# A change to a kernel

A Trainium2 kernel in Tile. Each change is traced through the code before it is run; then its result is given, and at the end why.

## The inputs

From the reference program:

~~~python
D_MODEL = 1024
BATCH = 1
SEQ = 512
DEPTH = 1
GRID_W = 64
CTX_LEN = 256
N_FOURIER_GROUPS = 4
FOURIER_GROUP_W = 128
FOURIER_W = N_FOURIER_GROUPS * FOURIER_GROUP_W
N_HEADS = 8
QK_NOPE = 64
QK_ROPE = 32
HEAD_QK = QK_NOPE + QK_ROPE
V_DIM = 64
Q_LORA = 256
KV_LORA = 128
MLA_W = N_HEADS * V_DIM
N_BRANCH = 2
D_FF = 4 * D_MODEL
D_IN = FOURIER_W + Q_LORA + KV_LORA + QK_ROPE + N_BRANCH * D_MODEL
ROPE_THETA = 10000.0
Q_BLOCK = 128
EPS = 1e-6
D_MIX = D_MODEL
D_CONV = D_MIX // 2
D_MLSTM = D_MIX - D_CONV
N_HEADS_2 = 4
HEAD_DIM = D_MLSTM // N_HEADS_2
CONV_WIDTH = 31
QK_CONV_WIDTH = 4
CHUNK = 128
N_GROUPS = 4
EXPERTS_PER_GROUP = 8
N_EXPERTS = N_GROUPS * EXPERTS_PER_GROUP
TOP_K = 2
D_EXPERT = D_MODEL // 2
MOE_BLOCK = 256
F_BIAS_LO = 3.0
F_BIAS_HI = 6.0
D_IN_2 = 2 * D_CONV + 4 * D_MLSTM + 2 * N_HEADS_2
_drawn_inputs = setup_inputs
def setup_inputs(seed=0):
    out = dict(first_inputs(seed))
    for name, value in second_inputs(seed + 1).items():
        if name != "x":
            out[name + "_2"] = value
    return out
def setup_inputs(seed=0):
    import zlib
    import numpy as np
    out = dict(_drawn_inputs(seed))
    spreads = {}
    factors = {'ctx': 3.928,
     'norm1_g': 4.459,
     'b_gate': 8.0,
     'q_norm_g': 8.0,
     'kv_norm_g': 8.0,
     'q_gain': 8.0,
     'k_gain': 8.0,
     'conv_b_2': 3.221,
     'conv_ln_g_2': 4.904,
     'conv_ln_b_2': 4.77,
     'qk_conv_b_2': 5.825,
     'mlstm_norm_g_2': 3.062,
     'norm_ffn_g_2': 2.908,
     'router_group_b_2': 8.0,
     'router_expert_b_2': 5.622,
     'final_norm_g_2': 2.806}
    for name, (base, spread) in spreads.items():
        noise = np.random.default_rng([zlib.crc32(name.encode()), seed]).standard_normal(out[name].shape)
        drawn = base * np.exp(spread * noise) if base else spread * noise
        out[name] = __import__('jax').numpy.asarray(drawn.astype(out[name].dtype))
    for name, factor in factors.items():
        out[name] = (out[name] * factor).astype(out[name].dtype)
    return out
~~~

## The kernel

This version passes the check below. Parts that the changes do not touch are left out, as marked.

~~~python
import math
from contextlib import ExitStack, contextmanager
import numpy as np
import concourse.bass as bass
import concourse.tile as tile
from concourse import mybir
from concourse._compat import with_exitstack
F32 = mybir.dt.float32
F32R = mybir.dt.float32r
BF = mybir.dt.bfloat16
I32 = mybir.dt.int32
AF = mybir.ActivationFunctionType
OP = mybir.AluOpType
AX = mybir.AxisListType
PSUM = bass.MemoryType.PSUM
DRAM = bass.MemoryType.DRAM
D = 1024
S = 512
NCTX = 256
KC = D // 128
NH = 8
HQK = 96
HID = 4096
NE = 32
FIX = 3
EPS = 1e-6
# ... lines 27 to 63 left out
def _rope():
    rows = S // 64
    row = np.repeat(np.arange(rows, dtype=np.float32), 64)
# ... lines 67 to 74 left out
VEC = {}
# ... lines 76 to 82 left out
ROW = {}
# ... lines 84 to 86 left out
    ROW[_name] = (_n, _n + _w)
    _n += _w
NROW = _n
def lay_out(p):
# ... lines 91 to 107 left out
    def unit(d):
# ... lines 109 to 121 left out
        if k == "dftg":
            n = np.arange(128)[:, None]
            half = (1 - 2 * (n % 2)) / math.sqrt(S)
# ... lines 125 to 153 left out
    def put(n, b):
        lo, hi = VEC[n]
# ... lines 156 to 177 left out
    put("conv_w", a["conv_w_2"][0].reshape(31, 4, 128).transpose(2, 1, 0))
    put("qk_w", a["qk_conv_w_2"][0].reshape(4, 8, 128).transpose(2, 1, 0))
    row = np.concatenate([
# ... lines 181 to 184 left out
    def tk(t):
        return t.reshape(4, 128, 32).transpose(1, 0, 2)
    rope = np.stack([tk(cos), tk(ssin)], axis=1)
    i = np.arange(128)
    cst = np.zeros((128, 5, 128), f)
    cst[:, 0] = np.eye(128)
    cst[:, 1] = i[:, None] <= i[None, :]
    cst[:, 2] = np.where(i[:, None] > i[None, :], 1e30, 0.0)
    cst[:, 3] = i[None, :]
    cst[:, 4, 0:32] = 32 - i[:32]
    cst[:, 4, 32:36] = 4 - i[:4]
# ... lines 196 to 210 stand in the diff
    nc = tc.nc
    act, dve, pool, pe = nc.scalar, nc.vector, nc.gpsimd, nc.tensor
    dbg = dbg or {}
    guards = {}
    def opened(name, **kw):
        g = tc.tile_pool(name=name, bufs=1, reuse_waits="tile", **kw)
        p = g.__enter__()
        guards[name] = g
        return p
    def closed(*names):
        for n in names:
            guards.pop(n).__exit__(None, None, None)
    ctx.callback(lambda: closed(*reversed(list(guards))))
    cp = opened("const")
    ws = opened("wst")
    wh = opened("whl")
    banks = {"p": opened("ps", space=PSUM), "mm": 4}
# ... lines 228 to 233 stand in the diff
        if len(shape) == 3:
            t = t.rearrange("p (a b) -> p a b", a=shape[1])
        elif len(shape) == 4:
            t = t.rearrange("p (a b c) -> p a b c", a=shape[1], b=shape[2])
        return t
    def pbig(*shape):
        return shaped(banks["p"].tile([128, 1024], F32, tag="big", name="big", bufs=2), shape or (128, 1024))
    def pmm(*shape):
        return shaped(banks["p"].tile([128, 512], F32, tag="mm", name="mm", bufs=banks["mm"]), shape or (128, 512))
    def pside():
        if banks["mm"] == 4:
            return pmm()
        return banks["p"].tile([128, 512], F32, tag="side", name="side", bufs=4 - banks["mm"])
    vec = cp.tile([128, NVEC], F32, name="vec")
    cst = cp.tile([128, 5, 128], F32, name="cst")
    cv = cp.tile([128, 2, 8], F32, name="cv")
    rowa = cp.tile([128, ROW["rb"][1]], F32, name="rowa")
    ident = cst[:, 0]
    ones = cp.tile([128, 128], F32, name="ones")
    cmat = cp.tile([128, KC, 32], F32, name="cmat")
    def V(n, j=0, p=128):
        lo, hi = VEC[n]
        return vec[:p, lo + j:lo + j + 1]
    def VV(n, a=0, b=None):
        lo, hi = VEC[n]
        return vec[:, lo + a:(hi if b is None else lo + b)]
# ... lines 260 to 269 left out
    class Stream:
        WB = 3
        LA = 2
        def __init__(self):
            self.first = 1 << 30
            self.items = []
            self.tiles = {}
            self.issued = [0, 0]
            self.keep = []
# ... lines 279 to 286 left out
        def add(self, src, what=None):
            self.items.append(src)
            return len(self.items) - 1
        def slot(self, i):
# ... lines 291 to 299 stand in the diff
        def issue(self, upto, queue=nc.sync):
            if self.order is None and upto >= self.first:
                upto = min(upto, self.first + 6 * FIX - 3)
            x = int(upto >= self.first)
            while self.issued[x] <= min(upto, (self.first, len(self.items))[x] - 1):
                i = self.issued[x]
                t = self.slot(i)
                src = self.items[i]
                if type(src) is tuple:
                    n, e, h = src
                    src = {"g": egv, "u": euv, "d": edv}[n]
                    src = src[e] if e < FIX else src[bass.ds(self.nth(e), 1)].rearrange("o p n -> (o p) n")
                    src = src[:, 2048 * h:2048 * h + 2048]
                dst = t
                if len(src.shape) == 3:
                    dst = t.rearrange("p (a b) -> p a b", a=src.shape[1])
                d = queue.dma_start(dst, src)
                if x:
                    n = 6 if len(self.items) - i > 24 else 2
                    if i - n in self.loads:
                        after(d, self.loads[i - n])
                    self.loads[i] = d
                self.tiles[i] = t
                self.issued[x] += 1
        def nth(self, e):
            if e not in self.reg:
                self.reg[e] = nc.values_load(self.order[0:1, e:e + 1], engines=[mybir.EngineType.SP], min_val=0,
# ... lines 327 to 338 stand in the diff
        def prep(self, u):
            while self.prepped <= min(u, len(units) - 1):
                k = self.prepped
                if units[k][0] in ("kvb", "qb"):
# ... lines 343 to 347 left out
                act.copy(h[:, :n], w)
                eng = pool if units[k] in ON_POOL else dve
                eng.tensor_tensor(l[:, :n], w, h[:, :n].bitcast(F32), op=OP.subtract)
                self.hl[k] = (h, l)
                self.prepped += 1
        def unit(self, *d):
            assert units[self.ui] == d, (units[self.ui], d)
# ... lines 355 to 357 left out
        def held(self, h, l, *d):
            k = self.ui
            assert units[k] == d and self.prepped == k, (units[k], d)
            n = self.width(d)
            w = self.block(self.ub[k // 2])[:, (k % 2) * 1024:(k % 2) * 1024 + n]
            act.copy(h, w)
            dve.tensor_tensor(l, w, h.bitcast(F32), op=OP.subtract)
            self.prepped += 1
            self.ui += 1
    st = Stream()
    ada_ap = io["ada_w"].rearrange("(k p) n -> k p n", p=128)
    nw = io["wd"].shape[0]
    wd = io["wd"].rearrange("n p a b -> n p (a b)")
    ada0 = io["ada0"].rearrange("c p k s n -> c p (k s n)")
# ... lines 372 to 376 left out
    for i in range(2, nw):
        if i == 10:
            for part in (1, 2):
                for k in range(KC):
                    ada_blk[part, k] = st.add(ada_ap[k][:, 2048 * part - 2048:2048 * part])
# ... lines 382 to 404 stand in the diff
                eblk[n, e, h] = st.add((n, e, h))
    def mm3(o, lh, ll, rh, rl, start, stop):
        pe.matmul(o, lh, rh, start=start, stop=False)
        pe.matmul(o, lh, rl, start=False, stop=False)
        pe.matmul(o, ll, rh, start=False, stop=stop)
    def sub(o, a, h):
        dve.tensor_tensor(o, a, h.bitcast(F32), op=OP.subtract)
    NEWT = 1597463007.0
    def rsqrt(pool_, v, n, p=128):
        s = pool_.tile([128, 3, n], F32, name="nwt", tag=f"nwt{n}", bufs=2)
        y, t, w = (s[:p, i] for i in range(3))
        c = 3.0 / 8
        dve.tensor_scalar(y.bitcast(I32), v.bitcast(I32), -0.5, NEWT, op0=OP.mult, op1=OP.add)
        dve.tensor_tensor(t, y, y, op=OP.mult)
        dve.tensor_tensor(t, t, v, op=OP.mult)
        dve.scalar_tensor_tensor(w, t, -10.0 / 3, t, op0=OP.add, op1=OP.mult)
        dve.scalar_tensor_tensor(y, w, 5.0, y, op0=OP.add, op1=OP.mult)
        dve.tensor_tensor(t, y, y, op=OP.mult)
        dve.scalar_tensor_tensor(w, t, -0.5 * c ** 3, v, op0=OP.mult, op1=OP.mult)
        dve.scalar_tensor_tensor(y, w, 1.5 * c, y, op0=OP.add, op1=OP.mult)
        return y
# ... lines 426 to 428 left out
    HX = opened("hx", side="right")
    R1 = opened("r1", side="right")
    st.start = R1
# ... lines 432 to 446 left out
    pool.dma_start(rowa, bass.AP(tensor=io["row"].tensor, offset=io["row"].offset, ap=[[0, 128], [1, ROW["rb"][1]]]))
    mod = cp.tile([128, 2, 48], F32, name="mod")
    class Ada:
# ... lines 450 to 457 left out
        def finish(self, pl):
# ... lines 459 to 463 left out
            lo = 16 * self.part
# ... lines 465 to 508 left out
    def modulated(k, *parts):
        w = []
        for s in parts:
            lo, n, hH, hL = ((0, 512, hxH, hxL), (512, 256, hcH, hcL))[s]
# ... lines 513 to 544 left out
    st.LA = 0
# ... lines 546 to 614 left out
    st.LA = 2
# ... lines 616 to 851 left out
    def head_T(h):
        qT = AT.tile([HQK, 2, 512], F32R, name="qT", tag="qT", bufs=2)
        kT = AT.tile([HQK, 2, 768], F32R, name="kT", tag="kT", bufs=2)
        for dst, src, n0, n, g in ((qT, qtok, 0, 4, "qg"), (kT, ktok, 0, 4, "kg"), (kT, ktok, 4, 2, "kg")):
# ... lines 856 to 859 left out
            gv = qgs[0:HQK] if g == "qg" else V(g, 0, HQK)
# ... lines 861 to 952 left out
                    x = AT.tile([128, 512], F32, name="xk", tag="xk", bufs=2)
# ... lines 954 to 976 left out
    drain(lift("wo", attH, attL, ya))
# ... lines 978 to 990 left out
    scratch = rstd
# ... lines 992 to 1005 left out
        v = pl.tile([128, 4], F32, name="rv", tag="rv", bufs=2)
# ... lines 1007 to 1126 left out
    pool.dma_start(bv, bass.AP(tensor=io["row"].tensor, offset=io["row"].offset + ROW["bv"][0], ap=[[0, 128], [1, 512]]))
# ... lines 1128 to 1134 left out
    def conv_tasks(c):
        pacc = RC.tile([128, 512], F32, name="pacc", tag="pacc", bufs=2)
        lo = VEC["conv_w"][0] + 31 * c
# ... lines 1138 to 1159 left out
    def qk_tasks(m, xp):
        def fin(a):
# ... lines 1162 to 1185 left out
    for m in range(4):
        pa = projected("a", m)
        run(PER)
        pg = projected("g", m)
        g = LM.tile([128, 512], F32, name="sq", tag="sq", bufs=2)
        act.activation(g, pg, AF.Sigmoid, bias=V("b_in", 4 + m))
# ... lines 1192 to 1272 left out
    def head(h):
# ... lines 1274 to 1280 left out
        wo = (0, 512, 896, 1152)
# ... lines 1282 to 1352 left out
        act.activation(enm, enm, AF.Exp, scale=-1.0)
# ... lines 1354 to 1396 left out
    WE = opened("we", side="right")
    st.keep += [WE.tile([128, 2048], F32, name=f"we{i}") for i in range(7)]
    st.issue(st.first + 6)
    RE = opened("re", side="right")
    h3 = [RE.tile([128, D], F32, name=f"h3{i}") for i in range(4)]
    oh = RE.tile([128, 2, 4, 32], F32, name="oh")
    gate = RE.tile([128, 2, 4], F32, name="gate")
    pos = RE.tile([128, 2, 4], F32, name="pos")
    code = RE.tile([128, 8, 8, 32], BF, name="code")
    codef = RE.tile([128, 8, 8, FIX], BF, name="codef")
    RQ = opened("rq", side="right")
    gB = RQ.tile([128, 1024], F32, name="gB")
    nc.sync.dma_start(gB, bass.AP(tensor=io["row"].tensor, offset=io["row"].offset + ROW["ffn"][0], ap=[[0, 128], [1, D]]))
# ... lines 1410 to 1420 left out
    x3w = []
# ... lines 1422 to 1432 left out
    for m in range(KC):
        next(g)
        if m == 3:
            st.issue(st.first + 9)
# ... lines 1437 to 1443 left out
    q = RQ.tile([128, 16, 4], F32, name="q")
    big = RQ.tile([128, 4, 4, 32], F32, name="rbig")
# ... lines 1446 to 1452 left out
    v3 = RQ.tile([128, 4], F32, name="v3")
    dve.tensor_scalar(v3, psq, 1.0 / D, EPS, op0=OP.mult, op1=OP.add)
    rs3 = rsqrt(RQ, v3, 4)
    for j in range(2):
        act.copy(lgs[64 * j:64 * j + 36], pl[64 * j:64 * j + 36])
    plg = pmm(128, 4, 36)
# ... lines 1459 to 1469 stand in the diff
    es = LE.tile([128, 512], F32, name="es")
    lg = RQ.tile([128, 4, 36], F32, name="lg")
    dve.tensor_tensor(lg, plg, rs3[:, :, None].to_broadcast([128, 4, 36]), op=OP.mult)
    dve.tensor_tensor(lg, lg, rowa[:, None, ROW["rb"][0]:ROW["rb"][1]].to_broadcast([128, 4, 36]), op=OP.add)
    def first_max(o, v, m, wrow, n, test):
        s = q[:, 15]
        dve.tensor_tensor(o, v, m[:, :, None].to_broadcast([128, 4, n]), op=OP.is_ge)
        dve.tensor_tensor(o, o, wrow[:, None, :].to_broadcast([128, 4, n]), op=OP.mult)
        dve.tensor_reduce(s, o, AX.X, OP.max)
        dve.tensor_tensor(o, o, s[:, :, None].to_broadcast([128, 4, n]), op=test)
    gl = lg[:, :, 0:4]
    el = lg[:, :, 4:36]
    w32, w4, pcol = cst[:, 4, 0:32], cst[:, 4, 32:36], cst[:, 4, 36:37]
    gm, se, m1, m2, g1_, g2_ = (q[:, j] for j in range(6))
    og = RQ.tile([128, 3, 4, 4], F32, name="og")
    dve.tensor_reduce(gm, gl, AX.X, OP.max)
    first_max(og[:, 2], gl, gm, w4, 4, OP.is_lt)
    em = big[:, 0]
    dve.scalar_tensor_tensor(
        em.rearrange("p i (a b) -> p i a b", a=4), og[:, 2, :, :, None].to_broadcast([128, 4, 4, 8]), -1e30,
        el.rearrange("p i (a b) -> p i a b", a=4), op0=OP.mult, op1=OP.add)
    dve.tensor_reduce(m1, em, AX.X, OP.max)
    first_max(oh[:, 0], em, m1, w32, 32, OP.is_equal)
    dve.scalar_tensor_tensor(em, oh[:, 0], -2e30, em, op0=OP.mult, op1=OP.add)
    dve.tensor_reduce(m2, em, AX.X, OP.max)
    first_max(oh[:, 1], em, m2, w32, 32, OP.is_equal)
    ob = RQ.tile([128, 4, 32], BF, name="ob")
# ... lines 1497 to 1501 left out
    oh8 = oh.rearrange("p z i e -> p (z i) e")
# ... lines 1503 to 1505 left out
    def fill_place(c, o, n):
        pool.tensor_tensor(c[:, :, 0], o, cst[:, 4, 39:47, None].to_broadcast([128, 8, n]), op=OP.mult)
        pool.tensor_tensor(c[:, :, 1], o, pcol[:, :, None].to_broadcast([128, 8, n]), op=OP.mult)
    def fill_parts(c, o, n):
        for k in range(6):
            pool.tensor_tensor(c[:, :, 2 + k], o, part[:, k // 3, k % 3, :, None].to_broadcast([128, 8, n]), op=OP.mult)
    fill_place(codef, oh8[:, :, 0:FIX], FIX)
    for z in range(2):
        dve.tensor_tensor(big[:, 1 + z], oh[:, z], pp, op=OP.mult)
    dve.tensor_reduce(pos, big[:, 1:3], AX.X, OP.add)
    NONE = 2048
# ... lines 1517 to 1579 stand in the diff
    dve.tensor_reduce(se, og[:, 1], AX.X, OP.add)
    dve.tensor_tensor(g1_, m2, m1, op=OP.subtract)
    ahold = act.activation(g2_, g1_, AF.Exp)
# ... lines 1583 to 1585 left out
    vals = RQ.tile([128, 2, 2, 4], F32, name="vals")
    dve.tensor_copy(vals[:, 0], rs3[:, None, :].to_broadcast([128, 2, 4]))
    dve.tensor_copy(vals[:, 1], gate)
    v8 = vals.rearrange("p v z i -> p v (z i)")
    part = RE.tile([128, 2, 3, 8], BF, name="part")
    rest = RQ.tile([128, 2, 8], F32, name="rest")
    dve.tensor_copy(part[:, :, 0], v8)
    dve.tensor_tensor(rest, v8, part[:, :, 0], op=OP.subtract)
    dve.tensor_copy(part[:, :, 1], rest)
    dve.tensor_tensor(part[:, :, 2], rest, part[:, :, 1], op=OP.subtract)
# ... lines 1596 to 1603 stand in the diff
    if "oh" in dbg:
        out_dbg("gate", gate)
        out_dbg("oh", oh)
    if stop == "R":
        return
    closed("rq")
    eunits = [(n, e, h, j) for e, ns in eorder for h in range(2) for j in range(2) for n in ns]
    nu = [0]
    last_of = {}
# ... lines 1613 to 1625 stand in the diff
            q += 1
    def eunit():
        fill()
# ... lines 1629 to 1693 stand in the diff
        dve.tensor_tensor(k4[:, 0], key[0:32], id32, op=OP.mult)
        dve.tensor_reduce(kc[:, 0:1], k4[:, 0], AX.X, OP.add)
        dve.tensor_scalar(k4[:, 1], key[0:32], kc[:, 0:1], None, op0=OP.is_gt)
        dve.tensor_reduce(kc[:, 1:2], k4[:, 1], AX.X, OP.add)
        dve.tensor_scalar(k4[:, 2], id32, kc[:, 1:2], None, op0=OP.mult)
        dve.tensor_scalar(k4[:, 3], cst[0:32, 3, 0:32], kc[:, 1:2], None, op0=OP.is_equal)
# ... lines 1700 to 1703 left out
        order = RE.tile([1, 32], I32, name="order")
        dve.tensor_copy(order, prk[0:1, 32:64])
        st.order = order
        dve.tensor_tensor(ohr, oh8, prk[:, None, 0:32].to_broadcast([128, 8, 32]), op=OP.mult)
        dve.tensor_reduce(rk, ohr, AX.X, OP.add)
        dve.tensor_tensor(ohr, cst[:, 3, None, 0:32].to_broadcast([128, 8, 32]), rk[:, :, None].to_broadcast([128, 8, 32]),
# ... lines 1710 to 1725 stand in the diff
                ws_ = eunit(), eunit()
# ... lines 1727 to 1733 stand in the diff
            return
        pg, pu = pmm(), pmm()
        for kk in range(4):
            if i == 0:
                next(ranks, None)
            ws_ = eunit(), eunit()
# ... lines 1740 to 1849 stand in the diff
def kernel(**inputs):
    import concourse.bacc as _bacc
    from concourse.bass_utils import run_bass_kernel_spmd as _run
    nc = _bacc.Bacc("TRN2", target_bir_lowering=False, num_devices=1)
    arrays, io = {}, {}
    for name, a in lay_out(inputs).items():
        a = np.ascontiguousarray(a)
        arrays[f"in_{name}_dram"] = a
        io[name] = nc.dram_tensor(f"in_{name}_dram", a.shape, mybir.dt.from_np(a.dtype), kind="ExternalInput").ap()
    out = nc.dram_tensor("out_0_dram", _OUT[0], mybir.dt.from_np(np.dtype(_OUT[1])), kind="ExternalOutput").ap()
    with tile.TileContext(nc, schedule_with_timeline_sim=True) as tc:
        mixer_kernel(tc, io, out)
    r = _run(nc, [arrays], core_ids=[0])
    return r.results[0]["out_0_dram"]
~~~

## The check

Each version is built for the chip and then run in the instruction-level simulator with its race detector on. The run must end, and the outputs must be finite and agree with the reference within bounds. A version can fail by a data race, a semaphore race, a deadlock, NaN or inf, wrong values, a read of memory that it has not written, or a refusal by the build. The simulator fills memory that was never written with NaN and refuses most reads of bytes that still belong to an earlier tile. Tile gives a tile its slot at its first write; tiles of one tag take their slots in the order in which the code first writes them, while other ready work may be reordered; a deadlock over slots is found when the kernel is built. The race detector takes semaphore waits and drains, with what follows from them, as order. Queue order serves between TensorE's matmuls and transposes, except in the row-tile case below; on another engine it does not order a compute instruction's write after an earlier compute instruction's read, whatever the distance. It also counts as data races, when nothing orders them, two engines on one PSUM bank and 32-partition quadrant, reads included; two matmuls from different row tiles of one tiling mode into one bank and quadrant; and two Pool instructions in which different Q7 cores both read or both write the same 16 partitions, the cores being counted from each operand's start partition. A wait on an engine's compute instruction covers its earlier compute instructions. Most reads of SBUF or PSUM bytes last written under another tensor's name are refused, padding included.

## Change 1, to the kernel above

~~~diff
--- before.py
+++ after.py
@@ -196,15 +196,18 @@
     cst[:, 4, 36] = i
     for r in range(2):
         cst[r::32, 4, 37 + r] = 1.0
-    cst[:, 4, 39:47] = 128 * (i[:8] % 4 - 16)
+    cst[:, 4, 39:47] = 128 * (i[:8] - 16)
+    cst[:, 4, 112] = i // 32
     cst[:, 4, 48:80] = 31 - i[:32] + 1e5 * np.maximum(FIX - i[:32], 0)
+    def experts(w):
+        return w.reshape(NE, -1, 128, w.shape[-1]).transpose(0, 2, 1, 3).reshape(NE, 128, -1)
     rw = kt(np.concatenate([a["router_group_w_2"][0], a["router_expert_w_2"][0]], axis=1))
     return {
         "xT": kt(a["x"][0].T), "ctxT": kt(a["ctx"][0].T),
         "cv": np.stack([cols(a["c"][0]), cols(a["c_ctx"])], axis=1),
         "ada0": a["ada_w"][0][:, :2048].reshape(8, 128, 2, 8, 128).transpose(3, 1, 0, 2, 4),
         "ada_w": a["ada_w"][0][:, 2048:], "wd": wd, "vec": vec, "row": row, "rope": rope, "cst": cst, "rw": rw,
-        "eg": a["expert_w_gate_2"][0], "eu": a["expert_w_up_2"][0], "ed": a["expert_w_down_2"][0],
+        "eg": experts(a["expert_w_gate_2"][0]), "eu": experts(a["expert_w_up_2"][0]), "ed": experts(a["expert_w_down_2"][0]),
     }
 @with_exitstack
 def mixer_kernel(ctx: ExitStack, tc: tile.TileContext, io, out, stop=None, dbg=None):
@@ -228,6 +231,7 @@
     dp = opened("dp", space=DRAM)
     h3d = dp.tile([S, D], F32, name="h3d")
     x3d = dp.tile([S, D], F32, name="x3d")
+    y2 = nc.dram_tensor("y2", (2 * S, D), F32, kind="Internal").ap()
     def shaped(t, shape):
         n = math.prod(shape[1:])
         t = t[:shape[0], :n]
@@ -291,9 +295,7 @@
             j = i - self.first
             if i < 10 and i not in self.ub.values():
                 return self.start.tile([128, 2048], F32, tag="w0", name="w0", bufs=7)
-            if j in (13, 14):
-                return self.keep[j - 3]
-            r = (j - 2 * (j > 14)) % 13
+            r = j % 18
             if j < 0 or 6 < r < 10:
                 return ws.tile([128, 2048], F32, tag="w", name="w", bufs=self.WB)
             return self.keep[r if r < 7 else r - 3]
@@ -327,12 +329,7 @@
                                              max_val=NE - 1)
             return self.reg[e]
         def block(self, i):
-            j = i - self.first
-            if j < 0:
-                self.issue(min(i + self.WB - 1, self.first - 1))
-            else:
-                u = j + 12 - j % 2
-                self.issue(self.first + (max(u, min(j + 14 - j % 2, 29)) if len(self.keep) == 12 else min(u, 14)))
+            self.issue(min(i + self.WB - 1, self.first - 1))
             return self.tiles[i]
         def width(self, d):
             return {"kvq": 832, "qb": 768, "dftg": 258}.get(d[0], 1024)
@@ -382,23 +379,25 @@
         st.ub[i] = st.add(wd[i])
     st.first = len(st.items)
     st.issued[1] = st.first
-    egv, euv = (io[n].rearrange("e (p k) n -> e p (k n)", p=128) for n in ("eg", "eu"))
-    edv = io["ed"].rearrange("e (p k) n -> e p (k n)", p=128)
+    egv, euv, edv = io["eg"], io["eu"], io["ed"]
     eblk = {}
     def rows(e):
-        return 128 if e < FIX else min(128, 2 * S // (e - FIX + 1))
+        return 128 if e < FIX + 8 else 64 if e < FIX + 13 else 32
     def few(e):
-        return rows(e) <= 64
-    many = [e for e in range(FIX, NE) if not few(e)]
-    less = [e for e in range(FIX, NE) if few(e)]
-    seq = list(range(FIX)) + many[:len(many) - len(less)]
-    for a, b in zip(many[len(many) - len(less):], less):
-        seq += [a, b]
-    assert sorted(seq) == list(range(NE)) and few(seq[-1])
+        return rows(e) == 64
+    def quad(e):
+        return rows(e) == 32
+    Q0 = FIX + 13
+    LASTS = 4
+    seq = list(range(FIX)) + [Q0]
+    for n in range(8):
+        seq += [Q0 + 1 + n, FIX + n]
+    seq += [Q0 + 9, FIX + 8, Q0 + 10, FIX + 9, Q0 + 11, FIX + 10, FIX + 11, FIX + 12] + list(range(NE - LASTS, NE))
+    assert sorted(seq) == list(range(NE))
     eorder = [(seq[0], "gu")]
-    for i in range(1, NE - 1):
+    for i in range(1, NE):
         eorder += [(seq[i], "gu"), (seq[i - 1], "d")]
-    eorder += [(seq[NE - 2], "d"), (seq[NE - 1], "gu"), (seq[NE - 1], "d")]
+    eorder += [(seq[NE - 1], "d")]
     for e, ns in eorder:
         for h in range(2):
             for n in ns:
@@ -1459,11 +1458,11 @@
     for i in range(4):
         t = slice(i * 128, i * 128 + 128)
         pe.matmul(plg[:, i], lgs[:, t], sel, start=True, stop=True)
-    closed("uh", "lm", "lx")
+    closed("uh", "lm", "lx", "whl")
     LE = opened("le")
-    st.keep += [LE.tile([128, 2048], F32, name=f"wm{i}") for i in range(3)]
+    st.keep += [LE.tile([128, 2048], F32, name=f"wm{i}") for i in range(6)]
     with tc.issue_after(x3w[-1].ins):
-        st.issue(st.first + 12)
+        st.issue(st.first + 15)
     def turned(nm, k, n):
         return LE.tile([128, k * n], F32, name=nm, tag=nm, bufs=2).rearrange("p (k n) -> p k n", k=k)
     xgT, hT = {}, {}
@@ -1517,63 +1516,83 @@
     holds = []
     key = scratch[:, 256:288]
     dve.scalar_tensor_tensor(key, pc, 32.0, cst[:, 4, 48:80], op0=OP.mult, op1=OP.add)
-    def queue_slots(b, A):
-        for z in range(2):
-            for i in range(4):
-                dve.tensor_scalar(A[:, 4 * z + i], cst[:, 3], pos[:, z, i:i + 1], -1.0 - 128 * b, op0=OP.subtract,
-                                  op1=OP.is_equal)
+    def queue_slots(b, A, at):
+        for j in range(8):
+            dve.tensor_scalar(A[:, j], cst[:, 3], at[:, j:j + 1], -1.0 - 128 * b, op0=OP.subtract, op1=OP.is_equal)
+    def parts_of(A, n):
+        return [(A[0], 0, n)] if len(A) == 1 else [(A[0], 0, Q0), (A[1], Q0, n)]
     def slots(b, keep, A, code, n):
         ps_ = pmm(128, 2, n)
-        for j in range(8):
-            pe.matmul(ps_, A[:, j], code[:, j, 0:2], start=(j == 0), stop=(j == 7))
-        ti = keep.tile([128, n], I32, name=f"idx{b}")
-        lo = scratch[:, 426:426 + n]
+        for a, lo, hi in parts_of(A, n):
+            for j in range(8):
+                pe.matmul(ps_[:, :, lo:hi], a[:, j], code[:, j, 0:2, lo:hi], start=(j == 0), stop=(j == 7))
+        ty, tx = (keep.tile([128, n], I32, name=f"id{c}{b}") for c in "yx")
+        lo, up_ = scratch[:, 424:424 + n], scratch[:, 456:456 + n]
         dve.tensor_scalar(lo, ps_[:, 1], float(NONE), None, op0=OP.add)
-        holds.append(dve.tensor_tensor(ti, lo, ps_[:, 0], op=OP.add))
-        return ti
+        dve.tensor_tensor(lo, lo, ps_[:, 0], op=OP.add)
+        dve.tensor_copy(ty, lo)
+        dve.tensor_scalar(up_, lo, S - 0.5, -float(S), op0=OP.is_ge, op1=OP.mult)
+        dve.tensor_tensor(lo, lo, up_, op=OP.add)
+        holds.append(dve.tensor_copy(tx, lo))
+        return tx, ty
     def slot_cols(b, keep, A, code, n):
         pg = pmm(128, 6, n)
-        for j in range(8):
-            pe.matmul(pg, A[:, j], code[:, j, 2:8], start=(j == 0), stop=(j == 7))
+        for a, lo, hi in parts_of(A, n):
+            for j in range(8):
+                pe.matmul(pg[:, :, lo:hi], a[:, j], code[:, j, 2:8, lo:hi], start=(j == 0), stop=(j == 7))
         sc = keep.tile([128, 2, n], F32, name=f"sc{b}")
         dve.tensor_reduce(sc, pg.rearrange("p (v c) e -> p v e c", v=2), AX.X, OP.add)
         dve.tensor_tensor(sc[:, 1], sc[:, 0], sc[:, 1], op=OP.mult)
         return sc
-    pm = RQ.tile([128, 1], F32, name="pm")
-    dve.tensor_reduce(pm, pos, AX.XY, OP.max)
-    pmt = pmm(1, 128)
-    pe.transpose(pmt, pm, ident)
-    pmx = RQ.tile([1, 1], F32, name="pmx")
-    dve.tensor_reduce(pmx, pmt, AX.X, OP.max)
-    last = RE.tile([1, 1], I32, name="last")
-    dve.tensor_copy(last, pmx)
     A0 = LE.tile([128, 8, 128], BF, name="A", tag="at")
-    queue_slots(0, A0)
-    idxf = slots("f", RE, A0, codef, FIX)
-    def half(j):
-        return st.keep[10 + j // 2][:, 1024 * (j % 2):1024 * (j % 2) + 1024]
+    pos8 = pos.rearrange("p z i -> p (z i)")
+    queue_slots(0, A0, pos8)
+    idxf, idyf = slots("f", RE, [A0], codef, FIX)
+    later = {}
+    wide = [i for i in range(NE) if not quad(seq[i])]
+    xs, ys = {}, {}
     def xg(i):
-        return h3[i % 2] if i < 6 or i % 4 > 1 else half(i % 4)
+        if i not in xs:
+            xs[i] = LE.tile([128, 256], F32, name="xq", tag="xq", bufs=4) if quad(seq[i]) else h3[wide.index(i) % 2]
+        return xs[i]
     def yt(i):
-        return h3[2 + i % 2] if i < 6 or i % 4 > 1 else half(2 + i % 4)
-    def where(e):
-        return bass.IndirectOffsetOnAxis(ap=(idxf if e < FIX else later["idx"])[0:rows(e), e:e + 1], axis=0)
+        if i not in ys:
+            ys[i] = LE.tile([128, 256], F32, name="yq", tag="yq", bufs=3) if quad(seq[i]) else h3[2 + wide.index(i) % 2]
+        return ys[i]
+    def at_rows(i, to):
+        e = seq[i]
+        t = {"x": idxf, "y": idyf}[to] if e < FIX else later[to]
+        n = 128 if quad(e) else rows(e)
+        return n, bass.IndirectOffsetOnAxis(ap=t[0:n, e:e + 1], axis=0)
+    def quarters(t):
+        return t.rearrange("t (q n) -> (t q) n", q=4)
     def gather(i):
-        e = seq[i]
-        return pool.indirect_dma_start(out=xg(i)[0:rows(e)], out_offset=None, in_=h3d, in_offset=where(e),
-                                       bounds_check=S - 1, oob_is_err=False)
+        q = quad(seq[i])
+        n, at = at_rows(i, "x")
+        return pool.indirect_dma_start(out=xg(i)[0:n], out_offset=None, in_=quarters(h3d) if q else h3d, in_offset=at,
+                                       bounds_check=(4 if q else 1) * S - 1, oob_is_err=False)
     gather(0)
     def xpose(i):
         e = seq[i]
-        x = xg(i).rearrange("p (a k) -> p a k", k=KC)
+        x = xg(i)
+        copy = act.copy if i % 2 else dve.tensor_copy
+        if quad(e):
+            t = turned("xgT", KC, 32)
+            p = pmm(128, 2, 128)
+            for j in range(2):
+                pe.transpose(p[:, j], x[:, j * 128:j * 128 + 128], ident)
+            copy(t.rearrange("p k n -> p (k n)"), p.rearrange("p j n -> p (j n)"))
+            xgT[i] = [t[:, k % 2 * 4 + k // 2] for k in range(KC)]
+            return
         n = 64 if few(e) else 128
-        t = xgT[i] = turned("xgT", KC, n)
+        t = turned("xgT", KC, n)
+        xgT[i] = [t[:, k] for k in range(KC)]
         q = 4 if i == 0 else KC
         for k in range(0, KC, q):
             p = (pmm if i == 0 else pbig)(128, q, 128)
             for j in range(q):
-                pe.transpose(p[:, j, 0:n], x[0:n, :, k + j], ident[0:n, 0:n])
-            (act.copy if i % 2 else dve.tensor_copy)(t[:, k:k + q], p[:, :, 0:n])
+                pe.transpose(p[:, j, 0:n], x[0:n, (k + j) * 128:(k + j) * 128 + 128], ident[0:n, 0:n])
+            copy(t[:, k:k + q], p[:, :, 0:n])
     second = gather(1)
     dve.tensor_tensor(og[:, 0], gl, gm[:, :, None].to_broadcast([128, 4, 4]), op=OP.subtract)
     act.activation(og[:, 1], og[:, 0], AF.Exp)
@@ -1596,8 +1615,7 @@
     with tc.issue_after(second.ins):
         fill_parts(codef, oh8[:, :, 0:FIX], FIX)
     xpose(0)
-    scf = slot_cols("f", RE, A0, codef, FIX)
-    later = {}
+    scf = slot_cols("f", RE, [A0], codef, FIX)
     frow = scratch[0:2, 0:512]
     def scol(v, e, n=128):
         return (scf if e < FIX else later["sc"])[0:n, v, e:e + 1]
@@ -1613,13 +1631,11 @@
     for k, (n, e, h, j) in enumerate(eunits):
         last_of[eblk[n, e, h] - st.first] = k
     passed = [0]
-    def before(q):
-        return q - (15 if 14 < q < 28 else 13)
     def fill():
         while passed[0] < len(last_of) and last_of[passed[0]] < nu[0] - 2:
             passed[0] += 1
         q = st.issued[1] - st.first
-        while q < len(last_of) and (q < 15 or before(q) < passed[0]):
+        while q < len(last_of) and (q < 16 or len(st.keep) == 15 and q < 18 + passed[0]):
             st.issue(st.first + q)
             if st.issued[1] - st.first == q:
                 return
@@ -1629,65 +1645,9 @@
         n, e, h, j = eunits[nu[0]]
         nu[0] += 1
         return st.tiles[eblk[n, e, h]][:, j * 1024:j * 1024 + 1024]
-    rv = nc.values_load(last, min_val=0, max_val=S)
-    with tc.If(rv > 128):
-        OV = opened("ov", side="right")
-        more = []
-        fill_place(code, oh8, 32)
-        fill_parts(code, oh8, 32)
-        for b in range(1, 4):
-            A = OV.tile([128, 8, 128], BF, name="A", tag="A", bufs=1)
-            queue_slots(b, A)
-            more += [(slots(b, OV, A, code, 32), slot_cols(b, OV, A, code, 32))]
-        x, xt = h3[2:4]
-        s = x[:, 0:512]
-        ht = OV.tile([128, 4, 128], F32, name="oht")
-        xk = x.rearrange("p (a k) -> p a k", k=KC)
-        s3 = s.rearrange("p (a k) -> p a k", k=4)
-        xt = xt.rearrange("p (k n) -> p k n", k=KC)
-        with tc.For_i(0, NE, 1) as e:
-            def piece(src, j):
-                t = OV.tile([128, 512], F32, name="ow", tag="ow", bufs=4)
-                nc.sync.dma_start(t, src[bass.ds(e, 1)].rearrange("o p n -> (o p) n")[:, j * 512:j * 512 + 512])
-                return t
-            for b in range(3):
-                ic = OV.tile([128, 1], I32, name="oic", tag="oic", bufs=1)
-                dve.tensor_copy(ic, more[b][0][:, bass.ds(e, 1)])
-                oc = OV.tile([128, 2], F32, name="occ", tag="occ", bufs=1)
-                dve.tensor_copy(oc[:, :, None], more[b][1][:, :, bass.ds(e, 1)])
-                dve.memset(x, 0.0)
-                pool.indirect_dma_start(out=x, out_offset=None, in_=h3d,
-                                        in_offset=bass.IndirectOffsetOnAxis(ap=ic[:, 0:1], axis=0),
-                                        bounds_check=S - 1, oob_is_err=False)
-                p = pbig(128, KC, 128)
-                for k in range(KC):
-                    pe.transpose(p[:, k], xk[:, :, k], ident)
-                act.copy(xt, p)
-                pg, pu = pmm(), pmm()
-                for k in range(KC):
-                    pe.matmul(pg, xt[:, k], piece(egv, k), start=(k == 0), stop=(k == KC - 1))
-                    pe.matmul(pu, xt[:, k], piece(euv, k), start=(k == 0), stop=(k == KC - 1))
-                act.activation(s, pg, AF.Silu, scale=oc[:, 0:1])
-                dve.scalar_tensor_tensor(s, pu, oc[:, 1:2], s, op0=OP.mult, op1=OP.mult)
-                p = pmm(128, 4, 128)
-                for k in range(4):
-                    pe.transpose(p[:, k], s3[:, :, k], ident)
-                act.copy(ht, p)
-                py = pbig()
-                for k in range(4):
-                    for z in range(2):
-                        n = slice(z * 512, z * 512 + 512)
-                        pe.matmul(py[:, n], ht[:, k], piece(edv, 2 * k + z), start=(k == 0), stop=(k == 3))
-                act.copy(x, py)
-                pool.indirect_dma_start(out=x3d, out_offset=bass.IndirectOffsetOnAxis(ap=ic[:, 0:1], axis=0),
-                                        in_=x, in_offset=None, bounds_check=S - 1, oob_is_err=False, compute_op=OP.add)
-        closed("ov")
-    WO = opened("wo", side="right")
-    st.keep += [WO.tile([128, 2048], F32, name=f"wm{i}") for i in range(3, 5)]
-    st.issue(st.first + 14)
     def by_count():
         k4 = scratch[0:32, 288:416].rearrange("p (a b) -> p a b", a=4)
-        kc = scratch[0:32, 424:426]
+        kc = scratch[0:32, 488:490]
         rk = scratch[:, 416:424]
         ohr = scratch[:, 0:256].rearrange("p (a b) -> p a b", a=8)
         id32 = ident[0:32, 0:32]
@@ -1710,16 +1670,49 @@
                           op=OP.is_equal)
         fill_place(code, ohr, 32)
         fill_parts(code, ohr, 32)
+        dve.tensor_scalar(beyond, rk, FIX + 7.5, 64.0, op0=OP.is_ge, op1=OP.mult)
+        dve.tensor_scalar(more_, rk, Q0 - 0.5, 32.0, op0=OP.is_ge, op1=OP.mult)
+        dve.scalar_tensor_tensor(beyond, beyond, -128.0, more_, op0=OP.add, op1=OP.add)
+        dve.tensor_tensor(beyond, beyond, pos8, op=OP.add)
+        pm = RE.tile([128, 1], F32, name="pm")
+        dve.tensor_reduce(pm, beyond, AX.X, OP.max)
+        pool.tensor_copy(A4.rearrange("p j (q r) -> p j q r", q=4), A0[:, :, None, 0:32].to_broadcast([128, 8, 4, 32]))
         yield 1
-        later["idx"] = slots(0, RE, A0, code, 32)
+        tx, ty = slots(0, RE, [A0, A4], code, 32)
+        for t in (tx, ty):
+            dve.tensor_scalar(t[:, Q0:], t[:, Q0:], 4.0, cst[:, 4, 112:113], op0=OP.mult, op1=OP.add)
+        later["x"], later["y"] = tx, ty
+        pmt = pmm(1, 128)
+        pe.transpose(pmt, pm, ident)
+        pmx = RE.tile([1, 1], F32, name="pmx")
+        dve.tensor_reduce(pmx, pmt, AX.X, OP.max)
+        dve.tensor_scalar(last, pmx, 0.0, None, op0=OP.max)
         yield 1
-        later["sc"] = slot_cols(0, RE, A0, code, 32)
+        later["sc"] = slot_cols(0, RE, [A0, A4], code, 32)
+    last = RE.tile([1, 1], I32, name="last")
+    beyond = RE.tile([128, 8], F32, name="beyond")
+    more_ = RE.tile([128, 8], F32, name="more")
+    A4 = RE.tile([128, 8, 128], BF, name="A4")
     ranks = by_count()
-    es2 = A0.rearrange("p a b -> p (a b)").bitcast(F32)[0:64]
+    es2 = LE.tile([64, 512], F32, name="es2")
     def gate_up(i):
         e = seq[i]
         s = es[0:64 if few(e) else 128]
         x = xgT[i]
+        if quad(e):
+            p = pmm()
+            for kk in range(4):
+                ws_ = eunit(), eunit()
+                for z in range(2):
+                    k = 2 * kk + z
+                    for q in range(4):
+                        n = z * 512 + q % 2 * 256
+                        pe.matmul(p[32 * q:32 * q + 32, 0:256], x[k], ws_[q // 2][:, n:n + 256], start=k == 0, stop=k == KC - 1)
+            s, t = es[0:64, 0:256], es2[:, 0:256]
+            act.activation(s, p[0:64, 0:256], AF.Silu, scale=scol(0, e, 64))
+            act.copy(t, p[64:128, 0:256])
+            dve.scalar_tensor_tensor(s, t, scol(1, e, 64), s, op0=OP.mult, op1=OP.mult)
+            return
         if few(e):
             p = pmm()
             for kk in range(4):
@@ -1727,7 +1720,7 @@
                 for z in range(2):
                     k = 2 * kk + z
                     for a, w in enumerate(ws_):
-                        pe.matmul(p[64 * a:64 * a + 64], x[:, k], w[:, z * 512:z * 512 + 512], start=k == 0, stop=k == KC - 1)
+                        pe.matmul(p[64 * a:64 * a + 64], x[k], w[:, z * 512:z * 512 + 512], start=k == 0, stop=k == KC - 1)
             act.activation(s, p[0:64], AF.Silu, scale=scol(0, e, 64))
             act.copy(es2, p[64:128])
             dve.scalar_tensor_tensor(s, es2, scol(1, e, 64), s, op0=OP.mult, op1=OP.mult)
@@ -1740,110 +1733,202 @@
             for z in range(2):
                 k = 2 * kk + z
                 for p, w in zip((pg, pu), ws_):
-                    pe.matmul(p, x[:, k], w[:, z * 512:z * 512 + 512], start=k == 0, stop=k == KC - 1)
+                    pe.matmul(p, x[k], w[:, z * 512:z * 512 + 512], start=k == 0, stop=k == KC - 1)
         act.activation(s, pg, AF.Silu, scale=scol(0, e))
         dve.scalar_tensor_tensor(s, pu, scol(1, e), s, op0=OP.mult, op1=OP.mult)
     def hidden_T(i):
+        if quad(seq[i]):
+            p = pmm(128, 2, 64)
+            for j in range(2):
+                pe.transpose(p[:, j], es[0:64, j * 128:j * 128 + 128], ident[0:64, 0:64])
+            t = turned("hT", 2, 64)
+            dve.tensor_copy(t, p)
+            hT[i] = [t[:, k % 2, 32 * (k // 2):32 * (k // 2) + 32] for k in range(4)]
+            return
         n = 64 if few(seq[i]) else 128
-        s3 = es[0:n].rearrange("p (a k) -> p a k", k=4)
         p = pmm(128, 4, 128)
         for k in range(4):
-            pe.transpose(p[:, k, 0:n], s3[:, :, k], ident[0:n, 0:n])
-        t = hT[i] = turned("hT", 4, n)
+            pe.transpose(p[:, k, 0:n], es[0:n, k * 128:k * 128 + 128], ident[0:n, 0:n])
+        t = turned("hT", 4, n)
+        hT[i] = [t[:, k] for k in range(4)]
         dve.tensor_copy(t, p[:, :, 0:n])
-    def down_few(i):
-        p, h = pmm(), hT[i]
-        for k in range(4):
-            w = eunit()
-            for z in range(2):
-                pe.matmul(p[64 * z:64 * z + 64], h[:, k], w[:, z * 512:z * 512 + 512], start=k == 0, stop=k == 3)
-        return p[0:64], p[64:128]
     def down(i):
         e = seq[i]
-        if i == NE - 4:
-            act.dma_start(frow, io["row"][0, ROW["fin"][0]:ROW["fin"][0] + D].rearrange("(z n) -> z n", z=2))
-        y = yt(i)
-        if few(e):
-            for z, p in enumerate(down_few(i)):
-                act.copy(y[0:64, z * 512:z * 512 + 512], p)
+        y, h = yt(i), hT[i]
+        if quad(e):
+            p = pmm()
+            for k in range(4):
+                w = eunit()
+                for q in range(4):
+                    pe.matmul(p[32 * q:32 * q + 32, 0:256], h[k], w[:, q * 256:q * 256 + 256], start=k == 0, stop=k == 3)
+            act.copy(y, p[:, 0:256])
+        elif few(e):
+            p = pmm()
+            for k in range(4):
+                w = eunit()
+                for z in range(2):
+                    pe.matmul(p[64 * z:64 * z + 64], h[k], w[:, z * 512:z * 512 + 512], start=k == 0, stop=k == 3)
+            for z in range(2):
+                act.copy(y[0:64, z * 512:z * 512 + 512], p[64 * z:64 * z + 64])
         else:
             py = pbig()
             for k in range(4):
                 w = eunit()
                 for z in range(2):
                     n = slice(z * 512, z * 512 + 512)
-                    pe.matmul(py[:, n], hT[i][:, k], w[:, n], start=k == 0, stop=k == 3)
+                    pe.matmul(py[:, n], h[k], w[:, n], start=k == 0, stop=k == 3)
             act.copy(y[:, 0:512], py[:, 0:512])
             dve.tensor_copy(y[:, 512:], py[:, 512:])
-        sc = pool.indirect_dma_start(out=x3d, out_offset=where(e), in_=y[0:rows(e)], in_offset=None, bounds_check=S - 1,
-                                     oob_is_err=False, compute_op=OP.add)
-        for f in scattered[-1:] or x3w[0::2]:
-            wait_for(sc, f)
-        scattered.append(sc)
+        n, at = at_rows(i, "y")
+        z = 4 if quad(e) else 1
+        scattered.append(pool.indirect_dma_start(out=quarters(y2) if z == 4 else y2, out_offset=at, in_=y[0:n], in_offset=None,
+                                                 bounds_check=2 * z * S - 1, oob_is_err=False))
     def wait_for(a, b):
         tc.add_manual_dep(a.ins, b.ins.name, mybir.DependencyInfo(mybir.DependencyClass.Sync, mybir.DependencyReason.DATA),
                           reason="rows in DRAM")
     scattered = []
-    gathered = 2
-    for i in range(NE - 1):
-        gate_up(i)
-        xpose(i + 1)
-        if i:
-            down(i - 1)
-        while gathered < min(NE, i + 4 if i < 4 else i + 6):
-            gather(gathered)
-            gathered += 1
-        hidden_T(i)
-    down(NE - 2)
-    L = NE - 1
-    eL = seq[L]
-    X = [st.slot(len(st.items) + i) for i in range(4)]
-    fB = st.slot(len(st.items) + 4)[:, 0:D]
-    halves = [slice(z * 512, z * 512 + 512) for z in range(2)]
-    p = pbig()
-    for z, n in enumerate(halves):
-        pe.matmul(p[:, n], ident[0:2, z:z + 1].to_broadcast([2, 128]), frow, start=True, stop=True)
-    act.copy(fB, p)
-    gate_up(L)
-    xr = xg(L)
-    rd = pool.indirect_dma_start(out=xr[0:rows(eL)], out_offset=None, in_=x3d, in_offset=where(eL), bounds_check=S - 1,
-                                 oob_is_err=False)
-    wait_for(rd, scattered[-1])
-    for i in range(4):
-        ld = nc.sync.dma_start(X[i][:, 0:D], x3d[i * 128:i * 128 + 128, :])
-        wait_for(ld, scattered[-1])
-    hidden_T(L)
-    py = down_few(L)
-    y = yt(L)[0:64]
-    gs = WO.tile([64, 2], F32, name="gs")
-    for z, n in enumerate(halves):
-        act.copy(y[:, n], py[z])
-        dve.tensor_tensor(y[:, n], y[:, n], xr[0:64, n], op=OP.add)
-        act.activation(xr[0:64, n], y[:, n], AF.Square, accum_out=gs[:, z:z + 1])
-    v = WO.tile([64, 1], F32, name="gv")
-    dve.tensor_tensor(v, gs[:, 0:1], gs[:, 1:2], op=OP.add)
-    dve.tensor_scalar(v, v, 1.0 / D, EPS, op0=OP.mult, op1=OP.add)
-    r = rsqrt(WO, v, 1, 64)
-    dve.scalar_tensor_tensor(xr[0:64], y, r, fB[0:64], op0=OP.mult, op1=OP.mult)
+    gate_up(0)
+    rv = nc.values_load(last, min_val=0, max_val=S)
+    with tc.If(rv > 0):
+        OV = opened("ov", side="right")
+        more = []
+        fill_place(code, oh8, 32)
+        fill_parts(code, oh8, 32)
+        for b in range(4):
+            A = OV.tile([128, 8, 128], BF, name="A", tag="A", bufs=1)
+            queue_slots(b, A, beyond)
+            more += [(*slots(b, OV, [A], code, 32), slot_cols(b, OV, [A], code, 32))]
+        x, xt = h3[2:4]
+        s = x[:, 0:512]
+        ht = OV.tile([128, 4, 128], F32, name="oht")
+        xt = xt.rearrange("p (k n) -> p k n", k=KC)
+        with tc.For_i(0, NE, 1) as e:
+            def piece(src, j):
+                t = OV.tile([128, 512], F32, name="ow", tag="ow", bufs=4)
+                nc.sync.dma_start(t, src[bass.ds(e, 1)].rearrange("o p n -> (o p) n")[:, j * 512:j * 512 + 512])
+                return t
+            for b in range(4):
+                ic = OV.tile([128, 2], I32, name="oic", tag="oic", bufs=1)
+                for z in range(2):
+                    dve.tensor_copy(ic[:, z:z + 1], more[b][z][:, bass.ds(e, 1)])
+                oc = OV.tile([128, 2], F32, name="occ", tag="occ", bufs=1)
+                dve.tensor_copy(oc[:, :, None], more[b][2][:, :, bass.ds(e, 1)])
+                dve.memset(x, 0.0)
+                pool.indirect_dma_start(out=x, out_offset=None, in_=h3d,
+                                        in_offset=bass.IndirectOffsetOnAxis(ap=ic[:, 0:1], axis=0),
+                                        bounds_check=S - 1, oob_is_err=False)
+                p = pbig(128, KC, 128)
+                for k in range(KC):
+                    pe.transpose(p[:, k], x[:, k * 128:k * 128 + 128], ident)
+                act.copy(xt, p)
+                pg, pu = pmm(), pmm()
+                for k in range(KC):
+                    pe.matmul(pg, xt[:, k], piece(egv, k), start=(k == 0), stop=(k == KC - 1))
+                    pe.matmul(pu, xt[:, k], piece(euv, k), start=(k == 0), stop=(k == KC - 1))
+                act.activation(s, pg, AF.Silu, scale=oc[:, 0:1])
+                dve.scalar_tensor_tensor(s, pu, oc[:, 1:2], s, op0=OP.mult, op1=OP.mult)
+                p = pmm(128, 4, 128)
+                for k in range(4):
+                    pe.transpose(p[:, k], s[:, k * 128:k * 128 + 128], ident)
+                act.copy(ht, p)
+                py = pbig()
+                for k in range(4):
+                    for z in range(2):
+                        n = slice(z * 512, z * 512 + 512)
+                        pe.matmul(py[:, n], ht[:, k], piece(edv, 2 * k + z), start=(k == 0), stop=(k == 3))
+                act.copy(x, py)
+                pool.indirect_dma_start(out=y2, out_offset=bass.IndirectOffsetOnAxis(ap=ic[:, 1:2], axis=0),
+                                        in_=x, in_offset=None, bounds_check=2 * S - 1, oob_is_err=False)
+        closed("ov")
+    WO = opened("wo", side="right")
+    st.keep += [WO.tile([128, 2048], F32, name=f"wm{i}") for i in range(6, 8)]
+    fB = RE.tile([128, D], F32, name="fB")
+    N0 = NE - LASTS
+    stores = []
     fs = WO.tile([128, 4], F32, name="fs")
     v = WO.tile([128, 4], F32, name="fv")
-    stores = []
-    for a in range(0, 4, 2):
+    X, Y = [], []
+    def last_idx():
+        f = RE.tile([128, 4], F32, name="lf")
+        ids = RE.tile([128, 3], I32, name="li")
+        for n in range(LASTS):
+            r = slice(32 * n, 32 * n + 32)
+            e = seq[N0 + n]
+            dve.tensor_copy(f[r, 1:2], later["y"][r, e:e + 1])
+        dve.tensor_tensor(f[:, 1:2], f[:, 1:2], cst[:, 4, 112:113], op=OP.subtract)
+        dve.tensor_scalar(f[:, 1:2], f[:, 1:2], 0.25, None, op0=OP.mult)
+        dve.tensor_scalar(f[:, 3:4], f[:, 1:2], S - 0.5, -float(S), op0=OP.is_ge, op1=OP.mult)
+        dve.tensor_tensor(f[:, 0:1], f[:, 1:2], f[:, 3:4], op=OP.add)
+        dve.scalar_tensor_tensor(f[:, 2:3], f[:, 3:4], float(S), f[:, 0:1], op0=OP.add, op1=OP.add)
+        dve.tensor_copy(ids, f[:, 0:3])
+        return ids
+    def rows_of(t, c, o, n):
+        return pool.indirect_dma_start(out=o, out_offset=None, in_=t, in_offset=bass.IndirectOffsetOnAxis(ap=ids[:, c:c + 1], axis=0),
+                                       bounds_check=n - 1, oob_is_err=False)
+    def final_loads():
+        for i in range(4):
+            X.append(st.slot(len(st.items) + 2 * i))
+            Y.append(st.slot(len(st.items) + 2 * i + 1))
+            r = slice(i * 128, i * 128 + 128)
+            nc.sync.dma_start(X[i][:, 0:D], x3d[r])
+            for z, o in enumerate((X[i][:, D:], Y[i][:, 0:D])):
+                ld = nc.sync.dma_start(o, y2[z * S + i * 128:z * S + i * 128 + 128])
+                for f in scattered[:N0]:
+                    wait_for(ld, f)
+    def final_rows(a):
         for i in range(a, a + 2):
-            x, o = X[i][:, 0:D], X[i][:, D:]
+            x, y, o = X[i][:, 0:D], X[i][:, D:], Y[i][:, D:]
+            dve.tensor_tensor(x, x, y, op=OP.add)
+            dve.tensor_tensor(x, x, Y[i][:, 0:D], op=OP.add)
             act.activation(o, x, AF.Square, accum_out=fs[:, i:i + 1])
         dve.tensor_scalar(v[:, a:a + 2], fs[:, a:a + 2], 1.0 / D, EPS, op0=OP.mult, op1=OP.add)
         r = rsqrt(WO, v[:, a:a + 2], 2)
         for i in range(a, a + 2):
-            x, o = X[i][:, 0:D], X[i][:, D:]
-            pool.tensor_tensor(x, x, fB, op=OP.mult)
-            if i % 2:
-                act.activation(o, x, AF.Copy, scale=r[:, i - a:i - a + 1])
-            else:
-                dve.tensor_scalar(o, x, r[:, i - a:i - a + 1], None, op0=OP.mult)
+            x, o = X[i][:, 0:D], Y[i][:, D:]
+            dve.scalar_tensor_tensor(o, x, r[:, i - a:i - a + 1], fB, op0=OP.mult, op1=OP.mult)
             stores.append(nc.sync.dma_start(out[0, i * 128:i * 128 + 128, :], o))
-    sc = pool.indirect_dma_start(out=out[0], out_offset=where(eL), in_=xr[0:rows(eL)], in_offset=None, bounds_check=S - 1,
-                                 oob_is_err=False)
+    gathered = 2
+    for i in range(NE):
+        if i:
+            gate_up(i)
+        if i + 1 < NE:
+            xpose(i + 1)
+        if i:
+            down(i - 1)
+        hidden_T(i)
+        while gathered < NE and gathered <= i + 4 and (quad(seq[gathered]) or wide[wide.index(gathered) - 2] <= i + 1):
+            gather(gathered)
+            gathered += 1
+        if i == 6:
+            act.dma_start(frow, io["row"][0, ROW["fin"][0]:ROW["fin"][0] + D].rearrange("(z n) -> z n", z=2))
+            ids = last_idx()
+        if i == 8:
+            p = pbig()
+            for z in range(2):
+                pe.matmul(p[:, z * 512:z * 512 + 512], ident[0:2, z:z + 1].to_broadcast([2, 128]), frow, start=True, stop=True)
+            act.copy(fB, p)
+        if i == N0:
+            final_loads()
+        if i == NE - 2:
+            lx, ly, lz = h3[0:3]
+            rows_of(x3d, 0, lx, S)
+        if i == NE - 1:
+            final_rows(0)
+    down(NE - 1)
+    final_rows(2)
+    for c, o in ((1, ly), (2, lz)):
+        g = rows_of(y2, c, o, 2 * S)
+        for f in scattered:
+            wait_for(g, f)
+    dve.tensor_tensor(lx, lx, ly, op=OP.add)
+    dve.tensor_tensor(lx, lx, lz, op=OP.add)
+    gs = WO.tile([128, 2], F32, name="gs")
+    act.activation(ly, lx, AF.Square, accum_out=gs[:, 0:1])
+    dve.tensor_scalar(gs[:, 1:2], gs[:, 0:1], 1.0 / D, EPS, op0=OP.mult, op1=OP.add)
+    r = rsqrt(WO, gs[:, 1:2], 1)
+    dve.scalar_tensor_tensor(lz, lx, r, fB, op0=OP.mult, op1=OP.mult)
+    sc = pool.indirect_dma_start(out=out[0], out_offset=bass.IndirectOffsetOnAxis(ap=ids[:, 0:1], axis=0), in_=lz, in_offset=None,
+                                 bounds_check=S - 1, oob_is_err=False)
     for f in stores:
         wait_for(sc, f)
 _OUT = ((1, S, D), "float32")
~~~

### Trace

1. Hunks in order.
- `lay_out`: `cst[:, 4, 39:47]` becomes 128*(j-16). New column 112 is i//32. Expert weights are re-laid by `experts`.
- New raw DRAM tensor `y2` of 1024 x 1024, kind Internal.
- `slot`: ring of 18 (`r = j % 18`). `block` is simplified.
- `rows`/`few`/`quad`, `seq`, `eorder`: ranks 16..31 are quads of 32 rows.
- "whl" is closed, LE gives six keep tiles, and issue runs to first+15.
- `slots`, `slot_cols`, `xg`, `yt`, `gather`, `xpose`: new LE tags "xq" (4) and "yq" (3).
- `fill` thresholds change.
- The overflow block moves behind `gate_up(0)` and scatters into `y2`.
- `by_count` adds A4, `beyond` and `last`.
- `gate_up`, `hidden_T`, `down` gain quad forms. Scatters become plain writes.
- The tail gains `last_idx`, `final_loads` and `final_rows`.

2. Index arithmetic. For a matched slot, `lo` = 2048 + 128(j-16) + p = 128j + p, with j = 4z+i, so the value is z*512 + token. The values 128(j-16) are small multiples of 128, exact in bf16. An empty slot gives ty = 2048, above the bound 1023, and tx = 2048-512 = 1536, above 511. For quads: 4*2048+q = 8192+q against 4095, and 6144+q against 2047. Empty slots are therefore out of bounds in every form, and `oob_is_err=False` skips them.

3. Quad layout. A4 repeats A0's first 32 columns four times, so partition 32q+r holds slot r, and column 112 adds q. Row 4t+q of `quarters(h3d)` is features 256q..256q+255. `xpose` writes column j*128+32q+r, so chunk k = 2q+j sits at index j*4+q, which is `k % 2 * 4 + k // 2`. In `gate_up`, q = 0,1 are the gate halves and 2,3 the up halves. `hidden_T` takes k%2 = j and k//2 = q. These agree.

4. PSUM in the quad form. `p[32 * q:32 * q + 32, 0:256]` gives four column tiles of one bank, each in its own quadrant. `start` clears bits per bank and quadrant (the Trainium skill, PSUM page), so the interleaved groups do not disturb each other. All have K = 128, so no row tiles differ. Legal.

5. Ranks and overflow. `beyond` = pos-128 for ranks up to 10, pos-64 for 11..15 and pos-32 from 16. Slots match `at` = column+1+128b. `last` is written in the generator's third step, inside `gate_up(0)`, if one yield lies in the omitted lines; it is read after that. Nothing fails here on the printed lines.

6. Who writes the bytes of `xq` before they are read? `xs[i] = LE.tile([128, 256], F32, name="xq", tag="xq", bufs=4)` has one writer, the gather: `out=xg(i)[0:n]` with n = 128 and the index column of a quad expert. No memset precedes it. The first quad is i = 3 (`seq[3]` = Q0 = 16). Suppose it holds c tokens. Partitions 32q+c..32q+31 have index 6144+q, out of bounds by step 2, so nothing is written there. Then `pe.transpose(p[:, j], x[:, j * 128:j * 128 + 128], ident)` reads all 128 partitions.

7. Could every quad be full? 16 quad ranks in descending count, each with exactly 32 or more, would need a near-uniform draw of 1024 assignments over 32 experts. Ranks 28..31 are the smallest counts among the ranked experts. At least some fall short of 32, whatever the router gains. The first four quads each take a fresh slot of the tag, so there is no earlier `xq` data beneath.

8. What lies under the skipped partitions? LE is opened right after `closed("uh", "lm", "lx", "whl")`, so its bytes were last written under those pools' names, or never. The former code gathered only into `h3` or `half(j)` of the streamed keep tiles, all fully written beforehand. Wide experts still use `h3`, whose stale rows are finite and of the same name. For `xq` the check's rule bites: most reads of bytes last written under another tensor's name are refused, and never-written bytes are NaN.

9. `yq`: `act.copy(y, p[:, 0:256])` fills all 128 partitions before the scatter. `es2` is written in [0:64] by `act.copy` before its use. These are sound.

10. `y2` at the end. `final_loads` runs at i == N0 = 28 and reads all of `y2`, waiting on `scattered[:N0]`. Rows whose slot belongs to ranks 28..31 are not written by then; their scatters come from `down(28)`..`down(31)`. So this too is a read of never-written DRAM, and `dve.tensor_tensor(x, x, y, op=OP.add)` uses it. The final scatter into `out` replaces those rows, which shows that garbage was expected there. The later scatters also write rows that these loads read, and no printed wait orders them after the loads; whether Tile tracks a raw DRAM tensor is not shown.

11. Slots taken by `final_loads`. Expert blocks number 192. Gate/up of position i are blocks 6i-2..6i+1, and down of i-1 are 6i+2 and 6i+3. After `down(27)` the last consumed is 171. `st.slot(len(st.items) + 2 * i)` and its partner give j = 192..199, r = 12..17, 0, 1. Blocks 174..181 have the same r: 174 = 9*18+12. Are they already loaded? At the last `eunit` of `down(27)`, nu = 343 and `passed` reaches 170, so `fill` issues q < 188. Yes. Blocks 174 and 175 (gate/up of i = 29), 176 and 177 (down of 28) and 178..181 (gate/up of 30) are loaded and unused, and the `x3d` and `y2` loads go over them in the same keep tiles before their matmuls in code order. The weights of those experts become activations, with NaN from unwritten `y2` rows among them. That would give NaN or wrong values late in the run.

12. `last_idx`: (4t' + n - n)/4 returns z*512+token. Column 0 is the token, and column 2 is the other slot: for z=1, 0+token; for z=0, 512+token. Empty gives 1536, out of bounds for 511 and 1023. `lx`, `ly`, `lz` are `h3` tiles, written before. The closing gathers wait for all of `scattered`. Correct.

13. Weighing. Three faults stand: the partly filled `xq` read in the early quad transposes, the read of unwritten `y2` rows, and the overwriting of live weight slots at i = 28. The `xq` read comes first in execution and needs only a quad expert with under 32 tokens. If the simulator let it go, the late faults would still bring NaN, a race or wrong values. The forecast is a refused read of bytes that the kernel never wrote under that name.

Verdict before the run: it reads memory that it has not written, or goes out of bounds (chance of passing: 6 in 100).

### Result

The version produced NaN or inf.

~~~text
NonfiniteError: y2 has 2048 nan elements, 1.5625%
~~~

## Trying a fix

Step 10 found it: 2048 elements are two rows of `y2`, 1.5625% of one 128-row load. The repair gives `y2` finite rows before any scatter and orders later scatters after the loads. Step 11's live slots are also mended: `final_loads` moves to `NE - 2`.

~~~diff
--- before.py
+++ after.py
@@ -1572,4 +1572,8 @@
         return pool.indirect_dma_start(out=xg(i)[0:n], out_offset=None, in_=quarters(h3d) if q else h3d, in_offset=at,
                                        bounds_check=(4 if q else 1) * S - 1, oob_is_err=False)
+    def wait_for(a, b):
+        tc.add_manual_dep(a.ins, b.ins.name, mybir.DependencyInfo(mybir.DependencyClass.Sync, mybir.DependencyReason.DATA),
+                          reason="rows in DRAM")
+    init = nc.sync.dma_start(y2, io["ada_w"][:, 0:D])
     gather(0)
     def xpose(i):
@@ -1595,4 +1599,5 @@
             copy(t[:, k:k + q], p[:, :, 0:n])
     second = gather(1)
+    wait_for(second, init)
     dve.tensor_tensor(og[:, 0], gl, gm[:, :, None].to_broadcast([128, 4, 4]), op=OP.subtract)
     act.activation(og[:, 1], og[:, 0], AF.Exp)
@@ -1784,8 +1789,8 @@
         scattered.append(pool.indirect_dma_start(out=quarters(y2) if z == 4 else y2, out_offset=at, in_=y[0:n], in_offset=None,
                                                  bounds_check=2 * z * S - 1, oob_is_err=False))
-    def wait_for(a, b):
-        tc.add_manual_dep(a.ins, b.ins.name, mybir.DependencyInfo(mybir.DependencyClass.Sync, mybir.DependencyReason.DATA),
-                          reason="rows in DRAM")
+        for f in [init] + reads:
+            wait_for(scattered[-1], f)
     scattered = []
+    reads = []
     gate_up(0)
     rv = nc.values_load(last, min_val=0, max_val=S)
@@ -1874,5 +1879,6 @@
             for z, o in enumerate((X[i][:, D:], Y[i][:, 0:D])):
                 ld = nc.sync.dma_start(o, y2[z * S + i * 128:z * S + i * 128 + 128])
-                for f in scattered[:N0]:
+                reads.append(ld)
+                for f in scattered:
                     wait_for(ld, f)
     def final_rows(a):
@@ -1908,7 +1914,6 @@
                 pe.matmul(p[:, z * 512:z * 512 + 512], ident[0:2, z:z + 1].to_broadcast([2, 128]), frow, start=True, stop=True)
             act.copy(fB, p)
-        if i == N0:
+        if i == NE - 2:
             final_loads()
-        if i == NE - 2:
             lx, ly, lz = h3[0:3]
             rows_of(x3d, 0, lx, S)
~~~

Every `y2` row is finite before it is loaded, and the closing scatter replaces the output rows of the last four experts. After `gate_up(30)` blocks 174 to 181 are consumed, so the loads cover nothing live. The added waits all point backwards in code order, and no on-chip space is added. The risks are the DRAM-to-DRAM copy, the manual waits on it, and a fault in the tail or in the partly filled `xq` that the NaN hid. Chance of passing: 66 in 100.

The patched version passed the check.

The pass confirms that finite `y2` rows, the ordered scatters and the later `final_loads` suffice together; no hunk was tested alone, and it was not run on a chip. The copy from `ada_w` only gives the check finite values: the output rows computed from its contents are replaced by the last scatter into `out`, with or without it. The loads now stand at `NE - 2` and wait for the thirty scatters issued by then, two positions later than the change placed them. The overflow scatter carries no manual wait on `init` of its own. No manual wait orders the loads or the closing gathers after the overflow scatter, and whether the overflow block ran is not shown. The partly filled `xq` is untouched.

## Why change 1 failed

The deciding rule is the check's: memory that was never written holds NaN, and a bulk load reads every row whether or not its result is kept. Before the change the rows lived in `x3d`, filled by the `x3w` writes before any accumulating scatter, and the loads waited for `scattered[-1]`. For the unwritten rows alone a chip would likely end right, since the last scatter into `out` waits for `stores`. The second fault, which the message does not report but the printed code shows, would harm a chip: a ring slot may be reused only after its last block is consumed, or weights become activations.

The trace in hindsight. The trace put the wrong cause first: it forecast a refused read of `xq`, but the run went on to the `y2` loads. Step 10 holds the real cause, ranked late, and step 11 recounts the slots correctly.

Step 7's count stands: some of the sixteen quads fall short of 32. It does not settle the forecast. The first uses of the four `xq` slots are `seq[3]`, `seq[4]`, `seq[6]` and `seq[8]`, ranks 16 to 19. If each of these fills its 32 rows, later short gathers leave only rows of earlier `xq` tiles beneath them; if one is short, the rows that it skips stay unwritten for later tiles of its slot too. So a read of bytes that no `xq` tile wrote needs one of these four to be short.

The `xq` reads do come first, but step 13's forecast of a refusal there, and step 8's "the check's rule bites" as a prediction, are contradicted by the message. The patched version passes with that gather unchanged. Whether those four ranks were full is not shown, nor how the simulator counts rows that a gather skips.

Step 5 leaned on omitted yields.

To carry over. When an accumulating DRAM target becomes a fresh buffer filled by row scatters, list which rows are unwritten at each bulk read moved ahead of the last scatters, even if their results are later replaced. When those early loads borrow a weight ring, compare each slot with the last block consumed.
